# A change to a kernel

A Trainium2 kernel in raw Bass. Each change is traced through the code before it is run; then its result is given, and at the end why.

## The inputs

From the reference program:

~~~python
D_MODEL = 1024
BATCH = 1
SEQ = 256
DEPTH = 1
N_HEADS = 8
N_KV_HEADS = 2
HEAD_DIM = 64
WINDOW = 128
BLOCK = 128
ATTN_Q = N_HEADS * HEAD_DIM
ATTN_KV = N_KV_HEADS * HEAD_DIM
N_BUCKETS = 32
MAX_EXACT = N_BUCKETS // 2
MAX_DISTANCE = 128
GM_WIDTH = 512
GM_GROUPS = 4
GM_GROUP_DIM = GM_WIDTH // GM_GROUPS
GM_CHUNK = 128
IN_WIDTH = ATTN_Q + 2 * ATTN_KV + 2 * GM_WIDTH + 2 * D_MODEL
N_GROUPS = 4
EXPERTS_PER_GROUP = 8
N_EXPERTS = N_GROUPS * EXPERTS_PER_GROUP
TOP_K = 2
D_EXPERT = 512
MOE_BLOCK = 128
EPS = 1e-6
NEG = -1e30
DEPTH_2 = 2
CHUNK = 64
CONV_CH = 512
CONV_WIDTH = 3
GLA_HEADS = 4
GLA_DK = 64
GLA_DV = 128
GLA_KW = GLA_HEADS * GLA_DK
GLA_VW = GLA_HEADS * GLA_DV
GATE_RANK = 16
GATE_NORMALIZER = 16.0
GATE_LOG_MIN = -1.0
MIX_WIDTH = CONV_CH + GLA_VW
IN_WIDTH_2 = 3 * CONV_CH + 2 * GLA_KW + 2 * GLA_VW + GATE_RANK
D_FF = 2816
N_EXPERTS_2 = 8
D_FF_EXPERT = 2816
N_DENSE = (DEPTH_2 + 1) // 2
N_MOE = DEPTH_2 // 2
LN_EPS = 1e-5
RMS_EPS = 1e-6
def setup_inputs(seed=0):
    out = dict(first_inputs(seed))
    for name, value in second_inputs(seed + 1).items():
        if name != "x":
            out[name + "_2"] = value
    return out
def setup_inputs(seed=0):
    import zlib
    import numpy as np
    out = dict(_drawn_inputs(seed))
    spreads = {}
    factors = {'sinks': 4.456,
     'gm_ln_g': 3.038,
     'gm_ln_b': 2.764,
     'b_router_g': 8.0,
     'b_router_e': 3.885,
     'gk_b_2': 7.548,
     'gla_norm_w_2': 5.591}
    for name, (base, spread) in spreads.items():
        noise = np.random.default_rng([zlib.crc32(name.encode()), seed]).standard_normal(out[name].shape)
        drawn = base * np.exp(spread * noise) if base else spread * noise
        out[name] = jnp.asarray(drawn.astype(out[name].dtype))
    for name, factor in factors.items():
        out[name] = (out[name] * factor).astype(out[name].dtype)
    return out
~~~

## The kernel

This version passes the check below. Parts that the changes do not touch are left out, as marked.

~~~python
from contextlib import ExitStack
import math
import numpy as np
import concourse.bass as bass
from concourse import mybir
F32 = mybir.dt.float32
I32 = mybir.dt.int32
ALU = mybir.AluOpType
ACT = mybir.ActivationFunctionType
AX = mybir.AxisListType.X
P = 128
HALF = 64
D = 1024
KD = D // P
T = 256
TT = T // P
CH = 512
SLOTS = 6
SLOT = KD * CH
FU = 256
HEADS, HD, GROUP_HEADS = 8, 64, 4
POOL_HEADS = (6, 7)
ATTN_SCALE = HD ** -0.5
# ... lines 24 to 34 left out
UNITS = F2 // CH
# ... lines 36 to 49 left out
SQ, SK, SV, SGU, SGV, SGA, SGB = 0, 512, 640, 768, 1280, 1792, 2816
# ... lines 51 to 60 left out
class Ring:
    def __init__(self):
        self.seq, self.loads = 0, [0] * SLOTS
    def take(self, dmas):
        i, s = self.seq, self.seq % SLOTS
        self.seq += 1
        self.loads[s] += 16 * dmas
        return s, self.loads[s], (i - SLOTS + 1 if i >= SLOTS else None)
# ... lines 69 to 77 left out
def build(nc, a, out):
    with ExitStack() as ctx:
# ... lines 80 to 85 left out
        hT = sb("hT", [P, KD, T])
# ... lines 87 to 90 left out
        ident = sb("ident", [P, P])
# ... lines 92 to 99 left out
        modT = sb("modT", [P, 3, 48])
        scale_col = sb("scale_col", [P, KD])
        shift_col = sb("shift_col", [P, KD])
        colC = sb("colC", [P, 7, KD])
        w_router = sb("w_router", [P, KD, 36])
        b_router = sb("b_router", [P, 36])
        w_router2 = sb("w_router2", [P, KD, NE2])
# ... lines 107 to 113 left out
        vecC = rt[0:7 * KD, 0:P]
# ... lines 115 to 192 left out
        ps = ctx.enter_context(nc.psum_tensor("ps", [P, 8, CH], F32))
        ring_full = [sem(f"ring_full{i}") for i in range(SLOTS)]
# ... lines 195 to 200 left out
        v_full, v_free, a_full, a_free = sem("v_full"), sem("v_free"), sem("a_full"), sem("a_free")
        PH = [{n: sem(f"{n}_{ph}") for n in ("gate_full", "up_full", "silu_done", "hid_ready", "y_free", "y_full",
# ... lines 203 to 206 left out
        got_x, got_vec, got_pos, got_spatial, got_router, got_rows = (
            sem(s) for s in ("got_x", "got_vec", "got_pos", "got_spatial", "got_router", "got_rows"))
        got_layer, got_gains = sem("got_layer"), sem("got_gains")
# ... lines 210 to 219 left out
        S = {s: Count(sem(s)) for s in names}
# ... lines 221 to 224 left out
        def chunk_k(w, c0, c1):
            return w.rearrange("(k p) n -> p k n", p=P)[:, :, c0:c1]
        def slot(s, kt, cols):
            return ring[:, s, 0:kt * cols].rearrange("p (k n) -> p k n", k=kt)
# ... lines 229 to 233 left out
        gate_w, up_w = slot(moe2_slot(0), KD, CH), slot(moe2_slot(1), KD, CH)
        down_w = slot(moe2_slot(2), CH // P, D)
        tail_gate_w = ring[:, moe2_slot(3), 0:KD * TAIL].rearrange("p (k n) -> p k n", k=KD)
        tail_up_w = ring[:, moe2_slot(3), KD * TAIL:2 * KD * TAIL].rearrange("p (k n) -> p k n", k=KD)
        tail_down_w = slot(moe2_slot(4), TAIL // P, D)
# ... lines 239 to 246 left out
        def _(sp):
            r = Ring()
            def load(parts):
                s, _, free = r.take(len(parts))
                if free is not None:
                    sp.wait_ge(ring_free, free)
                at = 0
                for src in parts:
                    kt, n = src.shape[1], src.shape[2]
                    sp.dma_start(ring[:, s, at:at + kt * n].rearrange("p (k n) -> p k n", k=kt), src)\
                      .then_inc(ring_full[s], 16)
                    at += kt * n
            def load_chunks(w, c0, c1):
                for c in range(c0, c1):
                    load([chunk_k(w, c * CH, (c + 1) * CH)])
            def load_ada2(c0, c1):
                load_chunks(a["ada_w_2"][0], c0, c1)
            def load_at(at, i, j, src):
                s, _, free = at(i, j)
                kt, n = src.shape[1], src.shape[2]
                sp.wait_ge(ring_free, free)
                sp.dma_start(slot(s, kt, n), src).then_inc(ring_full[s], 16)
            def expert_cols(w, e, c0, n):
                return w[bass.ds(e, 1), :, c0:c0 + n].rearrange("o (k p) n -> p (o k) n", p=P)
            def expert_spans(w, e):
# ... lines 272 to 290 stand in the diff
                load_chunks(a["w_ada"][0], 2 * c, 2 * c + 2)
                load_chunks(w[:, SGU:], c, c + 1)
            load_ada2(0, 4)
            load([chunk_k(a["p_b"][0], 0, D)])
            load_ada2(4, 6)
            load([chunk_k(a["p_a"][0], 0, D)])
            load_ada2(6, 7)
            for c in range(2):
                load([chunk_k(a["w_o"][0], c * CH, (c + 1) * CH)])
            load_ada2(7, 10)
            at = r.loop(NE1 // 2, 6)
            with sp.Fori(0, NE1 // 2) as i:
                for a_ in range(2):
                    load_at(at, i, 2 * a_, expert_spans(a["w_gate"][0], i * 2 + a_))
                    load_at(at, i, 2 * a_ + 1, expert_spans(a["w_up"][0], i * 2 + a_))
# ... lines 306 to 308 left out
            for layer in range(2):
                for c0, c1 in C_IN2:
                    load([chunk_k(a["w_in_2"][layer], c0, c1)])
                for c0, c1 in W_OUT_CUTS:
                    load([chunk_k(a["w_out_2"][layer], c0, c1)])
                if layer == 0:
                    def load_ffn_down(u):
                        src = a["ffn_w_down_2"][0][u * CH:u * CH + W2[u], :]
                        load([src.rearrange("(k p) n -> p k n", p=P)])
                    def load_chunk(c):
                        if c < 2:
                            sp.wait_ge(H["mix_ready"], 2)
                        else:
                            sp.wait_ge(ada_step, KD * (c - 1))
                        sp.dma_start(ada_w[:, c % 2, :, :], chunk_k(a["ada_w_2"][1], c * CH, (c + 1) * CH))\
                          .then_inc(ada_full[c % 2], 16)
                    for u, n in enumerate(W2):
                        load([chunk_k(a["ffn_w_gate_2"][0], u * CH, u * CH + n)])
                        load([chunk_k(a["ffn_w_up_2"][0], u * CH, u * CH + n)])
# ... lines 328 to 334 left out
            assert r.seq == MOE2_SEQ
            wg, wu, wd = a["moe_w_gate_2"][0], a["moe_w_up_2"][0], a["moe_w_down_2"][0]
            KP = KD // PIECES
            def load_unit(e, c0, waits):
                gate, up, down = expert_cols(wg, e, c0, CH), expert_cols(wu, e, c0, CH), expert_rows(wd, e, c0, CH)
                for p in range(PIECES):
                    sp.wait_ge(*waits(p))
                    sp.dma_start(gate_w[:, KP * p:KP * (p + 1), :], gate[:, KP * p:KP * (p + 1), :])\
                      .then_inc(gate_piece[p], 16)
                sp.wait_ge(*waits(PIECES))
                for p in range(PIECES):
                    sp.dma_start(up_w[:, KP * p:KP * (p + 1), :], up[:, KP * p:KP * (p + 1), :])\
                      .then_inc(up_block, 16)
                for f in range(PIECES):
                    sp.wait_ge(*waits(PIECES + 1 + f))
                    sp.dma_start(down_w[:, f:f + 1, :], down[:, f:f + 1, :]).then_inc(down_piece[f], 16)
            def load_tail(e, waits):
                c0 = UNITS * CH
                sp.wait_ge(*waits[0])
                sp.dma_start(tail_gate_w, expert_cols(wg, e, c0, TAIL)).then_inc(tail_full["gate"], 16)
                sp.wait_ge(*waits[1])
                sp.dma_start(tail_up_w, expert_cols(wu, e, c0, TAIL)).then_inc(tail_full["up"], 16)
                sp.wait_ge(*waits[2])
                sp.dma_start(tail_down_w, expert_rows(wd, e, c0, TAIL)).then_inc(tail_full["down"], 16)
# ... lines 359 to 365 left out
            with sp.Fori(1, NE2) as e:
# ... lines 367 to 369 left out
            sp.wait_ge(H["x_ready"], 1)
            sp.dma_start(out[0].rearrange("(t p) d -> p t d", p=P), x[:, :, :]).then_inc(stored, 16)
            sp.wait_ge(stored, 16)
        @block.gpsimd
        def _(pool):
# ... lines 375 to 380 left out
            const(pool.memset(ident[:, :], 0.0))
            const(pool.affine_select(out=ident[:, :], in_=ident[:, :], compare_op=ALU.not_equal, fill=1.0, base=0,
# ... lines 383 to 394 left out
            for b, s in enumerate(bucket_starts()[MAX_EXACT - 1:] + [3e38]):
# ... lines 396 to 398 left out
            for part, (sign, base) in enumerate(((-1, 0), (1, -1))):
# ... lines 400 to 404 left out
            pool.dma_start(rowB[:, 0, 0:512], a["gm_ln_g"][0].partition_broadcast(P)).then_inc(got_rows, 16)
            pool.dma_start(rowB[:, 0, 512:1024], a["gm_ln_b"][0].partition_broadcast(P)).then_inc(got_rows, 16)
# ... lines 407 to 421 left out
            for b in range(BUCKETS):
                for i, h in enumerate(POOL_HEADS):
# ... lines 424 to 428 left out
                for i, h in enumerate(POOL_HEADS):
# ... lines 430 to 444 left out
            pool.dma_start(rowB[:, 0, :], a["final_g"].partition_broadcast(P)).then_inc(got_rows, 16)
# ... lines 446 to 453 left out
            def load_rows(n, one, two):
                pool.wait_ge(H["rows_used"], n)
                for i, v in enumerate((one, two)):
                    pool.dma_start(rowB[:, i, :], v.partition_broadcast(P)).then_inc(got_rows, 16)
            clear(0)
            load_rows(2, a["ln1_g_2"][0], a["ln1_b_2"][0])
            load_rows(3, a["ln2_g_2"][0], a["ln2_b_2"][0])
            load_rows(4, a["ln1_g_2"][1], a["ln1_b_2"][1])
            clear(1)
            load_rows(5, a["ln2_g_2"][1], a["ln2_b_2"][1])
        @block.scalar
        def _(act):
            def load(dst, src, s):
                act.dma_start(dst, src, allow_slow_non_contiguous=True).then_inc(s, 16)
            load(vecA[0:48, :], a["b_ada"][0].rearrange("(r p) -> r p", p=P), got_vec)
            load(vecA[48:56, :], a["c"][0].rearrange("(r p) -> r p", p=P), got_vec)
            load(vecA[56:64, :], a["norm1_g"][0].rearrange("(r p) -> r p", p=P), got_vec)
            load(vecA[64:72, :], a["norm2_g"][0].rearrange("(r p) -> r p", p=P), got_vec)
            load(vecA[72:80, :], a["c_2"][0].rearrange("(r p) -> r p", p=P), got_vec)
            load(vecA[80:104, :], a["conv_w_2"].rearrange("l j (r p) -> (l j r) p", p=P), got_vec)
            load(vecB, a["ada_b_2"].rearrange("l (r p) -> (l r) p", p=P), got_vec)
            load(posrow, a["positions"][0].partition_broadcast(P), got_pos)
            load(poscol[:, :], a["positions"][0].rearrange("(t p) -> p t", p=P), got_pos)
            load(relB, a["rel_bias"].rearrange("b h -> (b h)").partition_broadcast(P), got_pos)
            load(sinkB[:, :], a["sinks"][0].partition_broadcast(P), got_pos)
            ws = prob[:, 0, :].rearrange("p (g s) -> p g s", g=4)
            load(ws, a["gm_w_s"][0].rearrange("g t s -> t g s"), got_spatial)
            load(bsB[:, :, :], a["gm_b_s"][0].rearrange("g t -> (g t)").partition_broadcast(P)
                 .rearrange("p (g t) -> p g t", g=4), got_spatial)
            load(x[:, :, :], a["x"][0].rearrange("(t p) d -> p t d", p=P), got_x)
# ... lines 484 to 503 stand in the diff
                na[0] += 1
                return 4 + (na[0] - 1) % 4
            def transposed(shift):
                for t in range(TT):
                    bank = group()
                    for j in range(4):
                        ins = act.activation(hT[:, 4 + j, t * P:(t + 1) * P], ps[:, bank, j * P:(j + 1) * P],
                                             ACT.Identity, scale=scale_col[:, 4 + j:5 + j], bias=shift[:, 4 + j:5 + j])
                    ins.then_inc(a_free, 1)
            def sec(s, m=0):
                return modT[:, m, s * KD:(s + 1) * KD]
            def ada_copies(m, c0, c1):
                for c in range(c0, c1):
                    bank = group()
                    act.activation(ada_rows[m, c], ps[:, bank, :], ACT.Copy).then_inc(a_free, 1)
# ... lines 519 to 524 stand in the diff
                               ACT.Gelu_apprx_tanh).then_inc(a_free, 1)
            for t in range(TT):
                bank = group()
                act.activation(gv[:, t, :], ps[:, bank, :], ACT.Gelu_apprx_tanh).then_inc(a_free, 1)
            for gate, c0 in ((gaT, 4), (gbT, 8)):
                for g in range(4):
                    if g % 2 == 0:
                        ada_copies(0, c0 + g, c0 + g + 2)
                    bank = group()
                    act.activation(gate[:, 2 * g:2 * g + 2, :], ps[:, bank, :].rearrange("p (a b) -> p a b", a=2),
                                   ACT.Sigmoid).then_inc(a_free, 1)
            ada_copies(1, 0, 4)
            for g in range(6):
                act.wait_ge(H["scores_ready"], g + 1)
                nh = 4 if g < 2 else 2
                st = 4 * g if g < 2 else 8 + 2 * (g - 2)
# ... lines 541 to 602 left out
            for layer in range(2):
# ... lines 604 to 620 left out
                if layer == 0:
                    act.wait_ge(H["layer_used"], 1)
                    load_layer(1)
# ... lines 624 to 635 left out
        def _(dve):
            nv, nf = [0], [0]
# ... lines 638 to 644 left out
            def group():
                nf[0] += 1
                dve.wait_ge(v_full, nf[0])
                nv[0] += 1
                return (nv[0] - 1) % 4
            def freed(ins):
                ins.then_inc(v_free, 1)
            def freed_wait(ins):
                ins.then_inc(v_free, 1)
                dve.wait_ge(v_free, nv[0])
# ... lines 655 to 659 left out
            freed(dve.tensor_copy(colA[:, :], ps[:, b, 0:104]))
            b = group()
            freed_wait(dve.tensor_copy(colB[:, :], ps[:, b, 0:96]))
            step(dve.tensor_copy(stat[:, 120:121], colA[:, 0:1]), "cols_ready")
            dve.wait_ge(got_pos, 64)
# ... lines 665 to 674 left out
            for t, (lo, w) in enumerate(((0, P), (P, T))):
# ... lines 676 to 683 left out
            dve.tensor_reduce(quad_sum[:, :], ident[:, :].rearrange("p (a b) -> p a b", b=32)[:, :, 0], AX, ALU.add)\
# ... lines 685 to 690 left out
            for t in range(2):
                b = group()
                freed_wait(dve.tensor_tensor(wsT[:, 2 * t:2 * t + 2, :], ps[:, b, 0:256].rearrange("p (a b) -> p a b", a=2),
                                             triu[:, :].unsqueeze(1).to_broadcast([P, 2, P]), ALU.mult))
            def gates(m, one):
                for g in range(2):
                    for half in range(2):
                        b = group()
                        freed_wait(dve.tensor_scalar(gB[:, g, half * CH:(half + 1) * CH], ps[:, b, :], one, None, ALU.add))
# ... lines 700 to 719 left out
            def rstd(dst, src, mul, eps):
# ... lines 721 to 726 left out
                for _ in range(3):
# ... lines 728 to 738 left out
            def transposed(scale, shift):
                for t in range(TT):
                    b = group()
                    for k in range(4):
                        ins = dve.tensor_scalar(hT[:, k, t * P:(t + 1) * P], ps[:, b, k * P:(k + 1) * P],
                                                scale[:, k:k + 1], shift[:, k:k + 1], ALU.mult, ALU.add)
                    freed(ins)
                dve.wait_ge(v_free, nv[0])
                step(dve.memset(stat[:, 122:123], 0.0), "hT_ready", wait=False)
            def sec(s, m=0):
                return modT[:, m, s * KD:(s + 1) * KD]
            dve.wait_ge(got_x, 16)
            step(rms(tok), "tokens_normed", wait=False)
            dve.wait_ge(bias_started, 1)
            dve.wait_ge(consts_ready, 1)
            relative_bias(0, 2)
            def ada_columns(m, c0, c1):
                b = group()
# ... lines 757 to 764 stand in the diff
            relative_bias(2, 6)
            for g in range(2):
                b = group()
                freed(dve.tensor_copy(qT[:, 2 * g:2 * g + 2, :], bank2(b)))
            b = group()
# ... lines 770 to 775 stand in the diff
                for t in range(TT):
                    step(dve.tensor_tensor(v[:, t, :], v[:, t, :], g, ALU.mult))
                    if b is not None:
                        step(dve.tensor_tensor(v[:, t, :], v[:, t, :], b, ALU.add))
            def modulate(gain, shift, s_scale, s_shift, m):
                step(dve.tensor_scalar(scale_col[:, :], sec(s_scale, m), 1.0, None, ALU.add))
                if shift is None:
                    step(dve.tensor_copy(shift_col[:, :], sec(s_shift, m)))
                else:
                    step(dve.tensor_tensor(shift_col[:, :], scale_col[:, :], shift, ALU.mult))
                    step(dve.tensor_tensor(shift_col[:, :], shift_col[:, :], sec(s_shift, m), ALU.add))
                step(dve.tensor_tensor(scale_col[:, :], scale_col[:, :], gain, ALU.mult), "scale_ready")
                transposed(scale_col, shift_col)
            def stats(v, t, i):
                at = 84 + 12 * t + 6 * i
                return dve.bn_stats(stat[:, at:at + 6], v[:, t, i * 512:(i + 1) * 512])
# ... lines 792 to 816 left out
            dve.wait_ge(got_spatial, 32)
            for t in range(TT):
                b = group()
                step(dve.tensor_tensor(tok[:, t, 0:512].rearrange("p (a b) -> p a b", a=4), bank4(b), bsB[:, :, :], ALU.add))
                freed(dve.tensor_tensor(guT[:, :, t * P:(t + 1) * P], guT[:, :, t * P:(t + 1) * P],
                                        tok[:, t, 0:512].rearrange("p (a b) -> p a b", a=4), ALU.mult))
            dve.wait_ge(v_free, nv[0])
            step(dve.memset(stat[:, 125:126], 0.0), "yb_ready", wait=False)
            ada_columns(1, 0, 2)
            dve.wait_ge(v_free, nv[0])
# ... lines 827 to 834 left out
            for g in range(6):
# ... lines 836 to 842 left out
                freed_wait(dve.scalar_tensor_tensor(out=pg, in0=ps[:, b, :].rearrange("p (a b) -> p a b", a=nh),
# ... lines 844 to 854 left out
            for g in range(4):
                b = group()
                freed(dve.tensor_tensor(gbT[:, 2 * g:2 * g + 2, :], gbT[:, 2 * g:2 * g + 2, :], bank2(b), ALU.mult))
# ... lines 858 to 866 left out
            for g in range(6):
                b = group()
                freed_wait(dve.tensor_copy(pT[:, g, :], ps[:, b, :]))
                step(dve.memset(stat[:, 126:127], 0.0), "pT_ready", wait=False)
            for blk in range(2):
                b = group()
                freed(dve.tensor_copy(yaT[:, :, blk * P:(blk + 1) * P], bank4(b)))
            dve.wait_ge(v_free, nv[0])
            step(dve.memset(stat[:, 120:121], 0.0), "ya_ready", wait=False)
            ada_columns(1, 4, 5)
            for g in range(4):
                b = group()
                freed_wait(dve.tensor_tensor(gaT[:, 2 * g:2 * g + 2, :], gaT[:, 2 * g:2 * g + 2, :], bank2(b), ALU.mult))
# ... lines 880 to 883 left out
            def gated_sum(g, keep, cuts):
                for c0, c1 in cuts:
                    for t in range(TT):
                        b = group()
                        freed_wait(dve.tensor_tensor(tok[:, t, c0:c1], ps[:, b, 0:c1 - c0], gB[:, g, c0:c1], ALU.mult))
                        step(dve.scalar_tensor_tensor(out=x[:, t, c0:c1], in0=x[:, t, c0:c1], scalar=keep,
                                                      in1=tok[:, t, c0:c1], op0=ALU.mult, op1=ALU.add))
# ... lines 891 to 912 left out
            dve.wait_ge(got_router, 80)
            freed_wait(dve.tensor_tensor(logits, ps[:, b, 0:72].rearrange("p (a b) -> p a b", a=2),
                                         b_router[:, :].unsqueeze(1).to_broadcast([P, 2, 36]), ALU.add))
# ... lines 916 to 957 left out
            def slots(layer, ne, cap, extra):
# ... lines 959 to 971 left out
                freed_wait(dve.tensor_reduce(stat[:, 112:113], ps[:, b, 2 * ne:3 * ne], AX, ALU.max))
# ... lines 973 to 1061 left out
            def first_all(q):
                per = 2 * F1 // FU
                for j in range(4):
                    dve.wait_ge(q["side_full"], j + 1)
                    dve.tensor_copy(hT[:, 2 * j:2 * j + 2, :], ps[:, j, :].rearrange("p (k n) -> p k n", k=2))\
# ... lines 1067 to 1149 left out
            dve.wait_ge(v_free, nv[0])
            for layer in range(2):
                if layer == 0:
                    modulate(colC[:, 0, :], None, SC1, SH1, 1)
                else:
                    modulate(colC[:, 3, :], colC[:, 4, :], SC1, SH1, 2)
                step(dve.memset(stat[:, 123:124], 0.0), "gate_cols", wait=False)
                b = group()
                freed_wait(dve.tensor_copy(glT, ps[0:16, b, 0:T]))
# ... lines 1159 to 1164 left out
                for dst in (q2T, k2T, k_tok):
                    b = group()
                    freed_wait(dve.tensor_copy(dst, bank2(b)))
                b = group()
                dve.wait_ge(got_layer, 64 * (layer + 1))
                freed_wait(dve.tensor_tensor(gk, bank2(b), gkbB[:, :].unsqueeze(1).to_broadcast([P, 2, T]), ALU.add))
# ... lines 1171 to 1177 left out
                for g in range(2):
                    b = group()
                    freed(dve.tensor_copy(cbT[:, 2 * g:2 * g + 2, :], bank2(b)))
                for t in range(TT):
                    b = group()
                    freed_wait(dve.tensor_copy(v2[:, t, :], ps[:, b, :]))
# ... lines 1184 to 1188 left out
                for par in range(2):
                    b = group()
                    freed_wait(dve.tensor_tensor(scT[:, par, :, :], bank4(b),
                                                 chunk_triu[:, :].unsqueeze(1).to_broadcast([P, 4, P]), ALU.mult))
                step(dve.memset(stat[:, 125:126], 0.0), "gla_scores", wait=False)
                for c in range(3):
                    b = group()
                    if c == 0:
                        freed_wait(dve.tensor_copy(state[:, 0, :, :], ps[:, b, 0:2 * DV].rearrange("p (a b) -> p a b", a=2)))
                    else:
# ... lines 1199 to 1202 left out
                        freed_wait(ins)
                step(dve.memset(stat[:, 126:127], 0.0), "states_ready", wait=False)
                for g in range(2):
                    b = group()
                    freed_wait(dve.tensor_copy(ccT[:, 2 * g:2 * g + 2, :], bank2(b)))
                step(dve.memset(zT[:, :, 0:2], 0.0))
                for g in range(2):
                    b = group()
                    freed_wait(dve.tensor_tensor(zT[:, 2 * g:2 * g + 2, 2:T + 2], ccT[:, 2 * g:2 * g + 2, :], bank2(b), ALU.mult))
                for par in range(2):
                    b = group()
                    freed_wait(dve.tensor_copy(
# ... lines 1215 to 1242 left out
                for t in range(TT):
                    b = group()
                    freed_wait(dve.tensor_copy(ygT[:, :, t * P:(t + 1) * P], bank4(b)))
# ... lines 1246 to 1259 left out
                if layer == 0:
                    modulate(colC[:, 1, :], colC[:, 2, :], SC2, SH2, 1)
                else:
                    modulate(colC[:, 5, :], colC[:, 6, :], SC2, SH2, 2)
                dve.wait_ge(a_free, A_MIX[layer] + 12)
                if layer == 0:
# ... lines 1266 to 1268 left out
                    for j in range(S2):
                        dense_product(PH[1], 0, S2, j, j // 2, j % 2)
                        for _ in range(2 if j == 4 else 1):
# ... lines 1272 to 1281 left out
                else:
                    gain_x()
                    b = group()
                    freed_wait(dve.tensor_copy(r2(0, 8), ps[:, b, 0:16].rearrange("p (a b) -> p a b", a=2)))
# ... lines 1286 to 1310 left out
        def _(pe):
            r = Ring()
            nv, na = [0], [0]
            owed = [0]
            owed_to = [ring_free]
            def mm(*args, **kw):
                ins = pe.matmul(*args, **kw)
                if owed[0]:
                    ins.then_inc(owed_to[0], owed[0])
                    owed[0] = 0
                    return None
                return ins
# ... lines 1323 to 1329 left out
            def free(n=1, to=ring_free):
                assert not owed[0]
                owed[0], owed_to[0] = n, to
            def gv_():
                if nv[0] >= 4:
                    pe.wait_ge(v_free, nv[0] - 3)
                nv[0] += 1
                return (nv[0] - 1) % 4
# ... lines 1338 to 1342 left out
            def take(dmas=1):
                s, full, _ = r.take(dmas)
                pe.wait_ge(ring_full[s], full)
                return s
            def transposes(src, n, rows_, bank, rid=P):
                for j in range(n):
                    last = tr(ps[0:P, bank, j * rows_:(j + 1) * rows_], src(j), ident[0:rid, 0:rid])
# ... lines 1350 to 1352 left out
            pe.transpose(ps[:, gv_(), 0:104], vecA, ident[0:104, 0:104]).then_inc(v_full, 1)
            pe.transpose(ps[:, gv_(), 0:96], vecB, ident[0:96, 0:96]).then_inc(v_full, 1)
            pe.wait_ge(got_spatial, 32)
            for t in range(2):
                transposes(lambda j: prob[:, 0, (2 * t + j) * P:(2 * t + j + 1) * P], 2, P, gv_()).then_inc(v_full, 1)
            row_group = {}
            def ada_product(m, c):
                s = take()
                bank = ga_()
                for half in range(2):
                    for g in range(4):
                        k = 4 * half + g
                        last = mm(ps[32 * g:32 * g + 32, bank, :], csT[:, m, k:k + 1].to_broadcast([P, 32]),
                                  slot(s, KD, CH)[:, k, :], start=(half == 0), stop=(half == 1))
                last.then_inc(a_full, 1)
                free()
                row_group[m, c] = na[0]
            def ada_turn(m, c, bank, at):
                pe.wait_ge(a_free, row_group[m, c])
                for f in range(4):
                    for h in range(2):
                        lo = f * P + h * HALF
                        last = mm(ps[h * HALF:(h + 1) * HALF, bank, at + f:at + f + 1], ada_rows[m, c][:, lo:lo + HALF],
                                  quad_sum[:, :], start=True, stop=True)
                return last
            def gates(m):
                pe.wait_ge(H["gate_cols" if m else "mod_read"], m or 1)
                for s in (G1, G2):
                    for half in range(2):
                        bank = gv_()
                        for j in range(4):
                            col = s * KD + 4 * half + j
                            last = mm(ps[:, bank, j * P:(j + 1) * P], modT[:, m, col:col + 1].to_broadcast([P, P]),
                                      ident[:, :], start=True, stop=True)
                        last.then_inc(v_full, 1)
            def token_transposes(src, x_normed=None):
                for t in range(TT):
                    if x_normed is not None:
                        pe.wait_ge(H["x_normed"], x_normed + t)
                    for half, (bank, full) in enumerate(((gv_(), v_full), (ga_(), a_full))):
# ... lines 1393 to 1397 left out
            def feature_major(w, rhs, tiles, bank, cols=lambda f: f * P, kt=KD, m=P):
                for i, f in enumerate(tiles):
                    for k in range(kt):
                        last = mm(ps[0:m, bank, i * T:(i + 1) * T], w[:, k, cols(f):cols(f) + m], rhs(k),
                                         start=(k == 0), stop=(k == kt - 1))
                return last
            def token_major(lhs, w, t, c0, c1, bank, at=0, kt=KD):
                for k in range(kt):
                    last = mm(ps[:, bank, at:at + c1 - c0], lhs(k, t), w[:, k, c0:c1],
                                     start=(k == 0), stop=(k == kt - 1))
                return last
            def h_rhs(k):
                return hT[:, k, :]
            def h_lhs(k, t):
                return hT[:, k, t * P:(t + 1) * P]
            pe.wait_ge(silu_c, 1)
            pe.wait_ge(quads_ready, 1)
            bank = gv_()
            ada_product(0, 0)
            for c in range(1, 4):
                ada_product(0, c)
# ... lines 1419 to 1432 stand in the diff
            bank = gv_()
# ... lines 1434 to 1439 stand in the diff
            free()
            s = take()
            for t in range(TT):
                token_major(h_lhs, slot(s, KD, CH), t, 0, CH, ga_()).then_inc(a_full, 1)
            free()
            for part in range(2):
                turned = gv_()
                for c in range(2):
                    first = 4 + 4 * part + 2 * c
                    ada_product(0, first)
                    ada_product(0, first + 1)
                    s = take()
                    for g in range(2):
                        feature_major(slot(s, KD, CH), h_rhs, (2 * g, 2 * g + 1), ga_()).then_inc(a_full, 1)
                    free()
                    ada_turn(0, first, turned, 8 * c)
                    last = ada_turn(0, first + 1, turned, 8 * c + 4)
                last.then_inc(v_full, 1)
# ... lines 1458 to 1460 left out
            for t in range(TT):
                bank = gv_()
                for g in range(4):
                    last = mm(ps[:, bank, g * P:(g + 1) * P], gv[:, t, g * P:(g + 1) * P], wsT[:, g, :],
                                     start=True, stop=True)
                last.then_inc(v_full, 1)
            bank = gv_()
            ada_turn(1, 0, bank, 0)
            ada_turn(1, 1, bank, 4).then_inc(v_full, 1)
# ... lines 1470 to 1473 left out
            for g in range(6):
                nh = 4 if g < 2 else 2
                h0 = 4 * g if g < 2 else 2 * (g - 2)
                bank = gv_()
                for i in range(nh):
                    hd = h0 + i
                    base, j = HD * (hd // GROUP_HEADS), hd % GROUP_HEADS
                    q0, keys = (0, P) if g < 2 else (P, T)
                    last = mm(ps[:, bank, i * keys:(i + 1) * keys], qT[base:base + HD, j, q0:q0 + P],
                                     kT[base:base + HD, 0:keys], start=True, stop=True)
                last.then_inc(v_full, 1)
            bank = gv_()
            ada_turn(1, 2, bank, 0)
            ada_turn(1, 3, bank, 4).then_inc(v_full, 1)
            pe.wait_ge(H["yb_ready"], 1)
            s = take()
            for g in range(4):
                feature_major(slot(s, 4, D), lambda k: guT[:, k, :], (2 * g, 2 * g + 1), gv_(), kt=4).then_inc(v_full, 1)
            free()
            ada_product(1, 4)
            for g in range(6):
                pe.wait_ge(H["probs_ready"], g + 1)
                transposes(lambda j: prob[:, g, j * P:(j + 1) * P], 4, P, gv_()).then_inc(v_full, 1)
            for blk in range(2):
                pe.wait_ge(H["pT_ready"], 2 + 4 * blk)
                bank = gv_()
                for hd in range(HEADS):
                    base, kv = HD * (hd % 2), hd // GROUP_HEADS
                    dst = ps[base:base + HD, bank, (hd // 2) * P:(hd // 2 + 1) * P]
                    if blk == 0:
                        last = mm(dst, v_tok[:, 0, kv * HD:(kv + 1) * HD],
                                         pT[:, hd // 4, (hd % 4) * P:(hd % 4 + 1) * P], start=True, stop=True)
                    else:
                        for kt in range(2):
                            at = (2 * (hd % 2) + kt) * P
                            last = mm(dst, v_tok[:, kt, kv * HD:(kv + 1) * HD],
                                             pT[:, 2 + hd // 2, at:at + P], start=(kt == 0), stop=(kt == 1))
                last.then_inc(v_full, 1)
            ada_product(1, 5)
            ada_turn(1, 4, gv_(), 0).then_inc(v_full, 1)
            pe.wait_ge(H["ya_ready"], 1)
            s = take()
            for g in range(4):
                feature_major(slot(s, 4, D), lambda k: yaT[:, k, :], (2 * g, 2 * g + 1), gv_(), kt=4).then_inc(v_full, 1)
            free()
            ada_product(1, 6)
            ada_turn(1, 5, gv_(), 0).then_inc(v_full, 1)
            pe.wait_ge(H["merged_ready"], 4)
            for c in range(2):
                s = take()
                for t in range(TT):
                    token_major(lambda k, t: gaT[:, k, t * P:(t + 1) * P], slot(s, KD, CH), t, 0, CH, gv_())\
                        .then_inc(v_full, 1)
                free()
            ada_product(1, 7)
            bank = gv_()
            ada_turn(1, 6, bank, 0)
            ada_product(1, 8)
            ada_turn(1, 7, bank, 4).then_inc(v_full, 1)
# ... lines 1533 to 1535 left out
            pe.wait_ge(got_router, 80)
            def router(w, n):
                bank = gv_()
                for t in range(TT):
                    last = token_major(h_lhs, w, t, 0, n, bank, at=t * n)
                last.then_inc(v_full, 1)
            router(w_router, 36)
            def dense_in(q, gate, up, n, i, per, j):
                for h in range(n // FU):
                    if j + h:
                        pe.wait_ge(q["silu_done"], i * per + (j + h))
                    feature_major(gate, h_rhs, (2 * h, 2 * h + 1), 4).then_inc(q["gate_full"], 1)
                    if j + h:
                        pe.wait_ge(q["hid_ready"], i * per + (j + h))
                    feature_major(up, h_rhs, (2 * h, 2 * h + 1), 5).then_inc(q["up_full"], 1)
            def dense_down(q, w, n, i, per, j, unit, opens, closes):
                for h in range(n // FU):
                    pe.wait_ge(q["hid_ready"], i * per + (j + h + 1))
                    for t in range(TT):
                        for half in range(2):
                            for f in (2 * h, 2 * h + 1):
                                last = mm(ps[:, 2 * t + half, :], hid[:, unit % 2, f * T + t * P:f * T + (t + 1) * P],
# ... lines 1558 to 1560 left out
            def ada_columns(c):
                pe.wait_ge(ada_step, KD * (c + 1))
                for f in range(4):
                    for h in range(2):
                        lo = f * P + h * HALF
                        last = mm(ps[h * HALF:(h + 1) * HALF, 6, 4 * c + f:4 * c + f + 1],
                                  ada_part[:, c % 2, lo:lo + HALF], ones[:, 0:1], start=True, stop=True)
                last.then_inc(ada_cols, 1)
            def full_at(at, i, j):
                s, full, _ = at(i, j)
                pe.wait_ge(ring_full[s], full)
                return s
            def first_all(q, at):
                per = 2 * F1 // FU
                for j in range(4):
                    for kt in (2 * j, 2 * j + 1):
                        for t in range(TT):
                            c = (kt % 2) * T + t * P
                            last = tr(ps[:, j, c:c + P], h_tok[:, t, kt * P:(kt + 1) * P], ident[:, :])
                    last.then_inc(q["side_full"], 1)
                pe.wait_ge(q["side_free"], 4)
                with pe.Fori(0, NE1 // 2) as i:
                    for a_ in range(2):
                        gate_s = full_at(at, i, 2 * a_)
                        up_s = full_at(at, i, 2 * a_ + 1)
                        dense_in(q, slot(gate_s, KD, F1), slot(up_s, KD, F1), F1, i, per, 2 * a_)
                        free(2)
                    w = slot(full_at(at, i, 4), F1 // P, D)
                    dense_down(q, w, F1, i, per, 0, 0, True, True).then_inc(ring_free, 1)
                    w = slot(full_at(at, i, 5), F1 // P, D)
# ... lines 1591 to 1596 left out
            def second_all(q):
                with pe.Fori(0, NE2) as i:
                    for u in range(UNITS):
# ... lines 1600 to 1602 left out
                        free(PIECES + 1, unit_free)
# ... lines 1604 to 1607 left out
                    free(2, tail_free)
# ... lines 1609 to 1616 left out
            def dispatch(q, banks, i, k, picks, width):
                pe.wait_ge(q["pick_ready"], picks)
                for c in range(2):
                    bank = side(q, banks, i, k + c)
                    for kt in range(4):
                        for t in range(TT):
                            last = mm(ps[:, bank, kt * width:(kt + 1) * width],
# ... lines 1624 to 1626 left out
            def first_dispatch(q, banks, k, width):
                pe.wait_ge(q["pick_ready"], 1)
                for c in range(2):
                    for kt in range(4):
                        for t in range(TT):
                            last = mm(ps[:, banks[k + c], kt * width:(kt + 1) * width],
# ... lines 1633 to 1635 left out
            def combine_(q, banks, i, k, width):
                for c in range(4):
                    t, half = c // 2, c % 2
                    mm(ps[:, side(q, banks, i, k + c), :], pickT[0:width, t, :], y_slot[0:width, half * CH:(half + 1) * CH],
                       start=True, stop=True).then_inc(q["side_full"], 1)
            def weights_turned(q, banks, i, k, width):
                bank = side(q, banks, i, k)
                for t in range(TT):
                    last = tr(ps[0:width, bank, t * P:(t + 1) * P], pickw[:, t, 0:width], ident[:, :])
                last.then_inc(q["side_full"], 1)
            def by_halves(s, n, bank, cap, at):
                for f in range(n // P):
                    for k in range(KD):
                        for c in range(2):
                            last = mm(ps[c * HALF:(c + 1) * HALF, bank, f * cap:(f + 1) * cap],
                                      slot(s, KD, n)[:, k, f * P + c * HALF:f * P + (c + 1) * HALF],
                                      xT[:, k, at:at + cap], start=(k == 0), stop=(k == KD - 1))
                return last
            def gate_in(q, s, n, i, per, j, cap, at):
# ... lines 1655 to 1657 left out
                free()
# ... lines 1659 to 1662 left out
            def first_slots(q, at, cap):
                width, kf = EPG1 * cap, F1 // P
                first_dispatch(q, SIDE1, 5, width)
                with pe.Fori(0, NE1 // 2) as i:
# ... lines 1667 to 1671 left out
                    free()
# ... lines 1673 to 1675 left out
                    free()
# ... lines 1677 to 1679 left out
                    for half in range(2):
                        for f in range(kf):
                            for a_ in range(2):
                                last = mm(ps[a_ * cap:(a_ + 1) * cap, 4 + half, :], hid[:, a_, f * cap:(f + 1) * cap],
                                          slot(rows[a_], kf, D)[:, f, half * CH:(half + 1) * CH],
# ... lines 1685 to 1689 left out
            def second_slots(q, cap):
                halves = 2 * UNITS + 1
                def by_rows(n, k):
                    for f in range(CH // P):
                        for c in range(2):
                            last = mm(ps[c * HALF:(c + 1) * HALF, 6, f * cap:(f + 1) * cap],
                                      gate_w[:, k, f * P + c * HALF:f * P + (c + 1) * HALF], xT[:, k, 0:cap],
# ... lines 1697 to 1699 left out
                def by_tiles(w, bank, tiles):
                    for f in tiles:
                        for k in range(KD):
                            for c in range(2):
                                last = mm(ps[c * HALF:(c + 1) * HALF, bank, f * cap:(f + 1) * cap],
                                          w[:, k, f * P + c * HALF:f * P + (c + 1) * HALF], xT[:, k, 0:cap],
                                          start=(k == 0), stop=(k == KD - 1))
                    return last
                def down(w, f, stop):
                    for dt in range(KD):
                        for c in range(2):
                            last = mm(ps[c * HALF:(c + 1) * HALF, 4 + dt // 4, (dt % 4) * cap:(dt % 4 + 1) * cap],
                                      w[:, f, dt * P + c * HALF:dt * P + (c + 1) * HALF],
                                      hid[:, 0, f * cap:(f + 1) * cap], start=False, stop=stop, skip_group_check=True)
                    return last
                def unit(i, u):
# ... lines 1716 to 1722 left out
                    free(1, unit_free)
# ... lines 1724 to 1726 left out
                    free(1, unit_free)
# ... lines 1728 to 1733 left out
                def turned(i):
                    pe.wait_ge(q["y_free"], i * 2 + 1)
                    for half in range(2):
                        bank = side(q, SIDE2, i, half)
                        for j in range(4):
                            last = tr(ps[0:cap, bank, j * P:(j + 1) * P], yT[:, 4 * half + j, :], ident[:, :])
# ... lines 1740 to 1765 left out
            def settled():
                assert not owed[0]
                pe.wait_ge(v_free, nv[0])
# ... lines 1769 to 1786 left out
            def find_slots(layer, ne):
# ... lines 1788 to 1793 left out
                if layer == 0:
# ... lines 1795 to 1797 left out
                    ada_turn(1, 9, bank, 4).then_inc(v_full, 1)
# ... lines 1799 to 1804 left out
                last.then_inc(v_full, 1)
# ... lines 1806 to 1812 left out
            ada_turn(1, 11, bank, 4).then_inc(v_full, 1)
            for layer in range(2):
# ... lines 1815 to 1817 left out
                feature_major(glow_w, h_rhs, (0,), gv_(), cols=lambda f: 0, m=16).then_inc(v_full, 1)
                def features():
                    s = take()
                    for g in range(2):
                        feature_major(slot(s, KD, CH), h_rhs, (2 * g, 2 * g + 1), gv_()).then_inc(v_full, 1)
# ... lines 1823 to 1825 left out
                for g in range(2):
                    feature_major(w, h_rhs, (2 * g, 2 * g + 1), gv_()).then_inc(v_full, 1)
                bank = gv_()
                token_major(h_lhs, w, 0, T, 2 * T, bank)
                token_major(h_lhs, w, 1, T, 2 * T, bank, at=T).then_inc(v_full, 1)
# ... lines 1831 to 1836 left out
                last.then_inc(v_full, 1)
# ... lines 1838 to 1850 left out
                for t in range(TT):
                    token_major(h_lhs, slot(s, KD, CH), t, 0, CH, gv_()).then_inc(v_full, 1)
                free()
                pe.wait_ge(H["gla_in"], layer + 1)
                for par in range(2):
# ... lines 1856 to 1861 left out
                    last.then_inc(v_full, 1)
                for c in range(3):
# ... lines 1864 to 1869 left out
                    last.then_inc(v_full, 1)
# ... lines 1871 to 1874 left out
                for par in range(2):
# ... lines 1876 to 1891 left out
                    last.then_inc(v_full, 1)
                s = take()
                for t in range(TT):
                    token_major(h_lhs, slot(s, KD, CH), t, 0, CH, ga_()).then_inc(a_full, 1)
# ... lines 1896 to 1905 left out
                for t in range(TT):
                    pe.wait_ge(H["o_normed"], 2 * layer + t + 1)
                    transposes(lambda j: o_tok[:, t, j * P:(j + 1) * P], 4, P, gv_()).then_inc(v_full, 1)
# ... lines 1909 to 1918 left out
                if layer == 0:
                    pe.wait_ge(H["mix_ready"], 2)
                    pe.wait_ge(v_free, nv[0])
# ... lines 1922 to 1976 left out
~~~

## The check

Each version is built for the chip and then run in the instruction-level simulator with its race detector on. The run must end, and the outputs must be finite and agree with the reference within bounds. A version can fail by a data race, a semaphore race, a deadlock, NaN or inf, wrong values, a read of memory that it has not written, or a refusal by the build. The simulator fills memory that was never written with NaN and refuses most reads of bytes that still belong to an earlier tile.

## Change 1, to the kernel above

~~~diff
--- before.py
+++ after.py
@@ -272,19 +272,11 @@
                 return w[bass.ds(e, 1), :, :].rearrange("o (p k) n -> p (o k) n", p=P)
             def expert_rows(w, e, c0, n):
                 return w[bass.ds(e, 1), c0:c0 + n, :].rearrange("o (k p) n -> p (o k) n", p=P)
-            load_chunks(a["w_ada"][0], 0, 1)
+            load_chunks(a["w_ada"][0], 0, 2)
             sp.wait_ge(got_vec, 112)
-            sp.wait_ge(got_pos, 64)
-            sp.wait_ge(got_spatial, 32)
-            load_chunks(a["w_ada"][0], 1, 4)
+            load_chunks(a["w_ada"][0], 2, 4)
             w = a["w_in"][0]
-            s, _, free = r.take(8)
-            assert free is None
-            for half in range(2):
-                q_src = w[:, half * 256:half * 256 + 256].rearrange("(k p) (j d) -> p j k d", p=P, d=HD)
-                for j in range(4):
-                    sp.dma_start(slot(s, KD, CH)[:, :, j * P + half * HD:j * P + half * HD + HD], q_src[:, j])\
-                      .then_inc(ring_full[s], 16)
+            load([chunk_k(w, SQ, SK)])
             load([chunk_k(w, SK, SGU)])
             load_chunks(w[:, SGU:], 0, 2)
             for c in range(2, 6):
@@ -484,20 +476,11 @@
             act.wait_ge(H["cols_ready"], 1)
             act.activation(csT[:, 0, :], colA[:, 48:56], ACT.Silu)
             act.activation(csT[:, 1, :], colA[:, 72:80], ACT.Silu).then_inc(silu_c, 1)
-            for i, v in enumerate((a["final_g"], a["ln1_g_2"][0], a["ln1_b_2"][0], a["ln2_g_2"][0], a["ln2_b_2"][0],
-                                   a["ln1_g_2"][1], a["ln1_b_2"][1])):
-                load(vecC[i * KD:(i + 1) * KD, :], v.rearrange("(r p) -> r p", p=P), got_gains)
-            load(w_router[:, :, 0:4], a["w_router_g"][0].rearrange("(k p) n -> p k n", p=P), got_router)
-            load(w_router[:, :, 4:36], a["w_router_e"][0].rearrange("(k p) n -> p k n", p=P), got_router)
-            load(w_router2[:, :, :], a["router_w_2"][0].rearrange("(k p) n -> p k n", p=P), got_router)
-            load(b_router[:, 0:4], a["b_router_g"][0].partition_broadcast(P), got_router)
-            load(b_router[:, 4:36], a["b_router_e"][0].partition_broadcast(P), got_router)
             def load_layer(layer):
                 load(gkw2[:, :], a["gk_w2_2"][layer], got_layer)
                 load(glow_w[:, :, :], chunk_k(a["w_in_2"][layer], 3072, 3088), got_layer)
                 load(gkbB[:, :], a["gk_b_2"][layer].partition_broadcast(P), got_layer)
                 load(glnB[:, :], a["gla_norm_w_2"][layer].partition_broadcast(P), got_layer)
-            load_layer(0)
             na = [0]
             def group():
                 act.wait_ge(a_full, na[0] + 1)
@@ -519,6 +502,15 @@
             ada_copies(0, 0, 4)
             act.wait_ge(H["scale_ready"], 1)
             transposed(sec(SH1))
+            for i, v in enumerate((a["final_g"], a["ln1_g_2"][0], a["ln1_b_2"][0], a["ln2_g_2"][0], a["ln2_b_2"][0],
+                                   a["ln1_g_2"][1], a["ln1_b_2"][1])):
+                load(vecC[i * KD:(i + 1) * KD, :], v.rearrange("(r p) -> r p", p=P), got_gains)
+            load(w_router[:, :, 0:4], a["w_router_g"][0].rearrange("(k p) n -> p k n", p=P), got_router)
+            load(w_router[:, :, 4:36], a["w_router_e"][0].rearrange("(k p) n -> p k n", p=P), got_router)
+            load(w_router2[:, :, :], a["router_w_2"][0].rearrange("(k p) n -> p k n", p=P), got_router)
+            load(b_router[:, 0:4], a["b_router_g"][0].partition_broadcast(P), got_router)
+            load(b_router[:, 4:36], a["b_router_e"][0].partition_broadcast(P), got_router)
+            load_layer(0)
             for g in range(2):
                 bank = group()
                 act.activation(guT[:, 2 * g:2 * g + 2, :], ps[:, bank, :].rearrange("p (a b) -> p a b", a=2),
@@ -757,8 +749,6 @@
                 freed(dve.tensor_tensor(modT[:, m, 4 * c0:4 * c1], ps[:, b, 0:4 * (c1 - c0)],
                                         (colA, colB)[m][:, 4 * c0:4 * c1], ALU.add))
             ada_columns(0, 0, 4)
-            b = group()
-            freed_wait(dve.tensor_copy(colC[:, :, :], ps[:, b, 0:7 * KD].rearrange("p (a b) -> p a b", a=7)))
             step(dve.scalar_tensor_tensor(out=scale_col[:, :], in0=sec(SC1), scalar=1.0, in1=colA[:, 56:64],
                                           op0=ALU.add, op1=ALU.mult), "scale_ready")
             transposed(scale_col, sec(SH1))
@@ -770,6 +760,8 @@
             freed(dve.tensor_copy(kT, ps[:, b, 0:T]))
             b = group()
             freed(dve.tensor_copy(v_tok, ps[:, b, 0:T].rearrange("p (a b) -> p a b", a=2)))
+            b = group()
+            freed(dve.tensor_copy(colC[:, :, :], ps[:, b, 0:7 * KD].rearrange("p (a b) -> p a b", a=7)))
             dve.wait_ge(v_free, nv[0])
             step(dve.memset(stat[:, 123:124], 0.0), "qkv_ready", wait=False)
             def affine(v, g, b):
@@ -1419,14 +1411,20 @@
                 ada_turn(0, c - 1, bank, 4 * c - 4)
             ada_turn(0, 3, bank, 12).then_inc(v_full, 1)
             pe.wait_ge(consts_ready, 1)
-            pe.wait_ge(got_gains, 112)
-            pe.transpose(ps[:, gv_(), 0:7 * KD], vecC, ident[0:7 * KD, 0:7 * KD]).then_inc(v_full, 1)
             pe.wait_ge(H["tokens_normed"], 1)
             token_transposes(tok)
             hT_ready(1)
-            s = take(8)
+            s = take()
+            w = slot(s, KD, CH)
             for g in range(2):
-                feature_major(slot(s, KD, CH), h_rhs, (2 * g, 2 * g + 1), gv_()).then_inc(v_full, 1)
+                bank = gv_()
+                for i in range(2):
+                    for k in range(KD):
+                        for half in range(2):
+                            c0 = half * GROUP_HEADS * HD + (2 * g + i) * HD
+                            last = mm(ps[half * HALF:(half + 1) * HALF, bank, i * T:(i + 1) * T], w[:, k, c0:c0 + HD],
+                                      hT[:, k, :], start=(k == 0), stop=(k == KD - 1))
+                last.then_inc(v_full, 1)
             free()
             s = take()
             feature_major(slot(s, KD, T), h_rhs, (0,), gv_()).then_inc(v_full, 1)
@@ -1434,6 +1432,8 @@
             token_major(h_lhs, slot(s, KD, T), 0, P, T, bank)
             token_major(h_lhs, slot(s, KD, T), 1, P, T, bank, at=P).then_inc(v_full, 1)
             free()
+            pe.wait_ge(got_gains, 112)
+            pe.transpose(ps[:, gv_(), 0:7 * KD], vecC, ident[0:7 * KD, 0:7 * KD]).then_inc(v_full, 1)
             s = take()
             for g in range(2):
                 feature_major(slot(s, KD, CH), h_rhs, (2 * g, 2 * g + 1), ga_()).then_inc(a_full, 1)
~~~

### Trace

1. Hunks in order.
   - SP: the `w_ada` loads split 0–2, wait, 2–4. The waits on `got_pos` and `got_spatial` go. The eight-DMA q load becomes `load([chunk_k(w, SQ, SK)])` (ring slot 4, `ring_full[4]`).
   - ACT, first part: the loads of `vecC`, `w_router`, `w_router2`, `b_router` and `load_layer(0)` are removed from behind the `csT` activations.
   - ACT, second part: the same loads return after `transposed(sec(SH1))` (`got_gains`, `got_router`, `got_layer`).
   - DVE: the `colC` copy leaves its place after `ada_columns(0, 0, 4)`.
   - DVE: it returns after `v_tok`, as `freed` instead of `freed_wait`.
   - PE: the `vecC` transpose leaves its early place. q takes one DMA and writes 64-partition halves.
   - PE: the `vecC` transpose returns after the k/v products.

2. Ring order and counts. `load_chunks` 0–1 take seq 0 and 1, chunks 2–3 take seq 2 and 3, q takes seq 4 and k/v takes seq 5. All have `free` None, because `i >= SLOTS` fails below 6. On PE, `ada_product(0, 0..3)` takes seq 0–3, q takes seq 4 with `take()`, and k/v takes seq 5. For slot 4 both `Ring` objects now add 16 instead of 128. SP gives one `.then_inc(ring_full[s], 16)` and PE waits for 16. Every later value on slot 4 falls by 112 on both sides together, since the two printed rings hold the same rule in `loads`. The PE wait of 16 is met only by that one DMA in full.

3. Do the removed SP waits protect anything? `got_pos` 64 is four loads and `got_spatial` 32 is two. The consumers keep their own waits: DVE has `dve.wait_ge(got_pos, 64)` and `dve.wait_ge(got_spatial, 32)`, and PE has `pe.wait_ge(got_spatial, 32)` before reading `prob`. What SP writes right behind the removed waits is `ring`. If the position or spatial buffers lay in the ring, arrival alone would not have protected their readers from the old chunk loads, so those waits could not have been guarding such an overlap. The retained `got_vec` 112 is seven loads of 16, issued by ACT with no wait printed before them, so SP gets past it.

4. Contents of the q slot. The old slot column `j*128 + half*64 + d` held source column `half*256 + j*64 + d`. The new slot holds source columns 0–511 unchanged. PE reads `c0 = half * GROUP_HEADS * HD + (2 * g + i) * HD`, that is `half*256 + f*64` with f = 2g+i. First trip, g=0, i=0, half=0: c0 = 0, output partitions 0–63. With half=1: c0 = 256, partitions 64–127. Middle, g=1, i=0, half=0: c0 = 128. Last, g=1, i=1, half=1: c0 = 256+192 = 448, and the slice ends at 512. So tile f has head f below and head 4+f above, which is what the score code wants with `base = HD * (hd // GROUP_HEADS)`. Values agree.

5. Accumulation in the q bank. Each (i, half) runs k = 0..7, with the two halves interleaved in one bank. Could the start of half 1 clear half 0? The Trainium skill's PSUM page limits the clearing to the 32-partition quadrants that the matmul writes: half 0 covers quadrants 0 and 1, half 1 covers 2 and 3. They are disjoint. At i=1 the start clears the bits for columns of i=0 as well, but that group has already had its k=7, and only bits are cleared, not data. The columns are `i*T` to `i*T+256`, 512 fp32 at most, exactly one bank.

6. Legality of the q operands. The stationary operand is [128, 64], the moving operand [128, 256], and the output starts at partition 0 or 64. These are column tile positions the TensorE page allows. Both halves use the full 128 rows, so no two row tiles meet in a bank. The final `last` is half 1's k=7. Matmuls complete in program order by that page, so its `v_full` covers half 0 as well. `mm` returns None only for the one matmul carrying an owed free, which is not the last of 32 here.

7. Owed frees. After k/v, `free()` leaves one owed. The moved `pe.transpose` is a direct call, bypassing `mm`, so the free rides on the first matmul of the next `take()`. Could that take starve? It needs seq 6, and SP needs `ring_free` ≥ 6−6+1 = 1. That increment was given long before, by the first matmul after `ada_product(0, 0)`. The k/v free concerns a later load, so no wait closes on itself.

8. Order of the vector banks. PE's `gv_()` order from here: ada columns, two token transposes, q twice, k, v, `vecC`. DVE's order: `ada_columns(0, 0, 4)`, two in `transposed`, qT twice, kT, v_tok, colC. One for one. The total by `qkv_ready` is unchanged, so bank numbers rejoin after it. Within the shifted span both sides count modulo 4, and reuse is guarded by `pe.wait_ge(v_free, nv[0] - 3)`.

9. The weaker `freed` on `colC`. The next line is `dve.wait_ge(v_free, nv[0])`, which includes this copy before `qkv_ready`. The readers of `colC` are the `modulate` calls in the two layers, far behind. The copy's shape is unchanged: 56 columns viewed as 7 by 8.

10. A possible cycle through `got_gains`. PE waits for 112 = 7 × 16 after k/v. ACT issues those loads after `ada_copies(0, 0, 4)`, `scale_ready` and `transposed`. These need PE's four ada products, DVE's ada columns and PE's `token_transposes(tok)`, all ahead of the new wait. DVE raises `scale_ready` without needing `colC` any more. ACT then waits for gelu products that PE issues after the wait, but its DMAs are already issued. No cycle.

11. The life of `vecC` in `rt`. It is now written later and read between v and the gelu products. Does DVE or Pool scratch touch `rt` in that window? DVE runs `transposed` and `relative_bias(2, 6)`, and the helper's body is left out. Its first call, `relative_bias(0, 2)`, already ran with nothing printed ordering it against the old loads. The later routing use of `rt` follows colC's copy, which follows the PE read by `v_full`. No printed line conflicts, though the layout of `rt` is left out.

12. The other moved loads. `got_router` 80 is five loads, awaited by both PE and DVE before the router. `w_router`, `b_router` and `w_router2` have allocations of their own. `got_layer` gets 64 from layer 0, and DVE waits for 64·(layer+1). `load_layer` is still defined before its moved call, and `load_layer(1)` remains behind `layer_used`. PE's own wait for `glow_w` is among lines left out; the increments it would count are unaltered.

13. Weighing. Counts, bank order, head mapping and accumulation all agree, and the new wait closes no cycle. The riskiest new access is the later fill and read of `vecC` inside `rt`, ordered by `pe.wait_ge(got_gains, 112)` and, towards later users, by the `colC` copy before `dve.wait_ge(v_free, nv[0])`. Next is the half-wise q product, closed by the quadrant rule. The version is expected to pass, with the unseen aliasing as the remaining doubt.

Verdict before the run: it passes the check (chance of passing: 86 in 100).

### Result

The version failed with a data race.

~~~text
RaceCondition: Single-core race (core 0)
READ(modT) without proper synchronization with prior op WRITE(modT) which is DVE instruction #57, but this READ is only synchronized with DVE instructions through #56.
Prior Instruction I-1577 : DVE TensorTensor wait:S[v_full]>=5 out=[dt.float32@modT_set:[[144, 128], [1, 16]]] in=[dt.float32@ps_set:[[4096, 128], [1, 16]], dt.float32@colA_set:[[104, 128], [1, 16]]] op=AluOpType.add  update:S[v_free]++1
Current Instruction I-1578 : DVE TensorScalarPtr out=[dt.float32@scale_col_set:[[8, 128], [1, 8]]] in=[dt.float32@modT_set+8:[[144, 128], [1, 8]], 1, dt.float32@colA_set+56:[[104, 128], [1, 8]]] op0=AluOpType.add reverse0=False op1=AluOpType.mult reverse1=False apply_transpose=False is_tensor_scalar_addr=False is_scalar_tensor_tensor=True is_tensor_tensor_scan=False negate_second_output=False  update:S[scale_ready]++1
~~~

## Trying a fix

DVE instruction I-1577 (#57) is the write of `modT` columns 0-15 in `ada_columns(0, 0, 4)`, handed over by `freed`, which increments `v_free` without waiting. I-1578, the next DVE instruction, reads `modT` columns 8-15 through `sec(SC1)` and is synchronized only through #56. Before the change, the `colC` copy stood between them. Its `freed_wait` waited for `v_free` at `nv[0]`, so it covered both the copy and the earlier `modT` write. Moving the copy behind `v_tok` took that wait away; step 9 weighed only the readers of `colC`. The repair must order the reader after #57's completion. At the new place the `freed` copies are closed by the printed `dve.wait_ge(v_free, nv[0])`, and `ada_columns(1, 0, 2)` is followed by such a wait too. One wait before the `scale_col` computation therefore suffices and leaves the moved transpose alone.

~~~diff
--- before.py
+++ after.py
@@ -750,4 +750,5 @@
                                         (colA, colB)[m][:, 4 * c0:4 * c1], ALU.add))
             ada_columns(0, 0, 4)
+            dve.wait_ge(v_free, nv[0])
             step(dve.scalar_tensor_tensor(out=scale_col[:, :], in0=sec(SC1), scalar=1.0, in1=colA[:, 56:64],
                                           op0=ALU.add, op1=ALU.mult), "scale_ready")
~~~

At this point `nv[0]` is 5 and the `modT` write brings `v_free` to 5, so the wait is met by that write and earlier DVE work alone; it adds no count and cannot close a cycle. ACT's later `sec(SH1)` read is ordered too, since `scale_ready` is incremented by a DVE computation that comes behind the `modT` write. The remaining doubt is a second fault hidden behind this one, chiefly the later life of `vecC` in `rt`, whose other uses are left out. Chance of passing: 84 in 100.

The patched version passed the check.

The passing run confirms that the wait orders the `sec(SC1)` read after the `modT` write; the patched version was not run on a chip. It cures the fault with no more order than the read needs, and every part of the change stays. DVE gives up only starting the `scale_col` computation before that write completes. The pass also turned up nothing in the later fill of `vecC` in `rt`.

## Why change 1 failed

The rule is in the Trainium skill's VectorE page: the DRAIN does not make a same-engine read-after-write safe, so queue order alone does not let the next instruction read the result.

On a chip (not run) the hazard is real: that page measures stale reads between consecutive VectorE instructions without a semaphore. How many of the eight columns read would be stale is not settled.

The trace in hindsight. Step 8 saw the removed copy only as a place in the bank order, and step 9 judged the weaker `freed` only at its new site. Neither asked what the old `freed_wait` ordered for its neighbours. Step 10 says "DVE raises `scale_ready` without needing `colC` any more" and does not look at what else that line reads. The printed lines were enough: `freed` has only `then_inc`, `freed_wait` adds the wait, and `ada_columns` ends in `freed`.

Step 13 puts the remaining doubt in unseen aliasing around `rt`, while the fault lay in printed lines. Step 3 argues that the waits for the position and spatial loads could not have guarded an overlap with the ring, but settles it by supposition about buffers; the patched version also lacks those waits and passed, so no fault shows there. Step 4's columns, step 5's quadrants and step 2's drop of 112 recount correctly. Step 12's 80 and 64 do too.

To carry over. To find a same-engine read-after-write like this one when a VectorE instruction with a completion wait is moved away, list every earlier VectorE write that its wait covered, and check that no VectorE instruction before the next wait that covers the write reads one of them.
